# A change to a kernel

A Trainium2 kernel in raw Bass. Each change is traced through the code before it is run; then its result is given, and at the end why.

## The inputs

From the reference program:

~~~python
D_MODEL = 1024
BATCH = 1
SEQ = 512
DEPTH = 1
CHUNK = 64
SB_BLOCK = 128
SB_HEADS = 8
SB_HEAD_DIM = 64
SB_WIDTH = SB_HEADS * SB_HEAD_DIM
RET_HEADS = 8
RET_QK_DIM = 64
RET_V_DIM = 128
RET_QK_WIDTH = RET_HEADS * RET_QK_DIM
RET_V_WIDTH = RET_HEADS * RET_V_DIM
IN_COLS = 3 * SB_WIDTH + 2 * RET_QK_WIDTH + 2 * RET_V_WIDTH
N_BRANCHES = 2
ROPE_BASE = 10000.0
N_GROUPS = 4
EXPERTS_PER_GROUP = 4
N_EXPERTS = N_GROUPS * EXPERTS_PER_GROUP
TOP_K_IN_GROUP = 2
D_FF_EXPERT = 512
EPS = 1e-6
HEAD_DIM = 64
MIX_WIDTH = D_MODEL
N_HEADS_A = (MIX_WIDTH // 2) // HEAD_DIM
N_HEADS_B = (MIX_WIDTH // 2) // HEAD_DIM
D_NOPE = HEAD_DIM
D_ROPE = HEAD_DIM // 2
KV_RANK = 2 * HEAD_DIM
V_DIM = HEAD_DIM
IDX_HEADS = 8
IDX_DIM = HEAD_DIM
TOPK_MAX = 256
Q_BLOCK = 128
DILATED_PATTERNS = ((128, 1), (512, 4), (2048, 16))
CROSS_HEADS = 4
CROSS_HEAD_DIM = D_MODEL // CROSS_HEADS
MEM_TOKENS = 256
D_FF = 4 * D_MODEL
ROPE_THETA = 10000.0
NORM_EPS = 1e-6
_drawn_inputs = setup_inputs
def setup_inputs(seed=0):
    out = dict(first_inputs(seed))
    for name, value in second_inputs(seed + 1).items():
        if name != "x":
            out[name + "_2"] = value
    return out
def setup_inputs(seed=0):
    import zlib
    import numpy as np
    out = dict(_drawn_inputs(seed))
    spreads = {}
    factors = {'b_gate': 3.686,
     'ret_norm_g': 3.066,
     'b_group_router': 3.861,
     'b_expert_router': 4.508,
     'norm_mix_g_2': 3.004,
     'kv_norm_g_2': 8.0,
     'norm_cross_g_2': 8.0,
     'norm_mem_g_2': 8.0,
     'norm_mlp_g_2': 9.664,
     'norm_final_g_2': 7.425}
    for name, (base, spread) in spreads.items():
        noise = np.random.default_rng([zlib.crc32(name.encode()), seed]).standard_normal(out[name].shape)
        drawn = base * np.exp(spread * noise) if base else spread * noise
        out[name] = __import__('jax').numpy.asarray(drawn.astype(out[name].dtype))
    for name, factor in factors.items():
        out[name] = (out[name] * factor).astype(out[name].dtype)
    return out
~~~

## The kernel

This version passes the check below. Parts that the changes do not touch are left out, as marked.

~~~python
import numpy as np
import concourse.bass as bass
from concourse import mybir
F32 = mybir.dt.float32
FR = mybir.dt.float32r
I32 = mybir.dt.int32
U32 = mybir.dt.uint32
ACT = mybir.ActivationFunctionType
ALU = mybir.AluOpType
AX = mybir.AxisListType
P = 128
D = 1024
S = 512
KT = D // P
TB = S // P
# ... lines 16 to 18 left out
NG, NE = 4, 16
NR = NG + NE
FF = 512
MEM = 256
# ... lines 23 to 25 left out
FREQ_R = 16
EPS = 1e-6
BIG = 1e30
# ... lines 29 to 35 stand in the diff
COLS = {}
_at = 0
for _name, _n in [("mix", KT), ("bgate", 2 * KT), ("ret", KT), ("ffn", KT), ("end1", KT), ("mix2", KT), ("kv", 1),
# ... lines 39 to 42 left out
LAYERS = [("sb_q", 2), ("sb_k", 2), ("sb_v", 2), ("gate_sb", 4), ("sb_out", 2),
          ("ret_q", 2), ("ret_k", 2), ("ret_v", 4), ("ret_g", 4), ("gate_ret", 4), ("ret_out", 4), ("out", 4),
          ("k_mem", 4), ("v_mem", 4),
          ("keys", 2), ("q_idx", 2), ("q_nope", 2), ("q_rope", 1),
# ... lines 47 to 50 left out
FIRST_CHUNK, FIRST_TILE = {}, {}
_c = _t = 0
for _name, _n in LAYERS:
    FIRST_CHUNK[_name], FIRST_TILE[_name] = _c, _t
# ... lines 55 to 58 left out
def build(nc, d):
    BASE = 16512
    def at(name, kb, shape, dt=F32):
        return nc.alloc_sbuf_tensor_at(name, shape, dt, offset=BASE + int(kb * 1024))
    def sem(name):
        return nc.alloc_semaphore(name)
# ... lines 65 to 72 left out
    ident = at("ident", 128, [P, P])
# ... lines 74 to 76 left out
    before = at("before", 130, [P, P])
# ... lines 78 to 84 left out
    psum = nc.alloc_psum_tensor("psum", [P, 8, 512], F32)
    flat = psum[:, :, :].rearrange("p b n -> p (b n)")
    raw_landed = [sem(f"raw_landed{b}") for b in range(RING)]
    hi_ready = sem("hi_ready")
    lo_ready = sem("lo_ready")
    tile_done = sem("tile_done")
    bank_free = sem("bank_free")
    consts_landed = sem("consts_landed")
    def load_chunk(sp, c, i=0):
        if isinstance(c, int) and c >= N_CHUNKS:
            return
        if c >= RING:
            sp.wait_ge(lo_ready, c - 1 + RING * i)
        sp.dma_start(raw[c % RING][:, :], d["w_dense"][c + RING * i]).then_inc(raw_landed[c % RING], 16)
    def split_hi(act, c, tiles_before, i=0, ti=0):
        if c >= N_CHUNKS:
            return
        if c >= RING:
            act.wait_ge(tile_done, tiles_before + ti)
        act.wait_ge(raw_landed[c % RING], 16 * (c // RING + 1) + 16 * i)
        act.activation(w_hi[c % RING][:, :], raw[c % RING][:, :], ACT.Copy).then_inc(hi_ready, 1)
    def split_lo(pool, c, i=0):
        if c >= N_CHUNKS:
            return
        pool.wait_ge(hi_ready, c + 1 + RING * i)
        pool.tensor_tensor(w_lo[c % RING][:, :], raw[c % RING][:, :], w_hi[c % RING][:, :].bitcast(F32),
                           ALU.subtract).then_inc(lo_ready, 1)
# ... lines 112 to 122 left out
    def dense_sync(sp, name, after=None):
        n, k = turns(name)
        c0 = FIRST_CHUNK[name]
        def body(i):
            for b in range(k):
                load_chunk(sp, c0 + 4 + b, i)
                if after:
                    after(b)
        loop(sp, n, body)
    def dense_pool(pool, name, after=None, between=None):
        n, k = turns(name)
        c0 = FIRST_CHUNK[name]
        def body(i):
            for b in range(k):
                if after:
                    after(pool, i, b)
                split_lo(pool, c0 + 2 + b, i)
        if between:
            body(0)
            between()
# ... lines 143 to 149 stand in the diff
            act.wait_ge(bank_free, t0 + 4)
        def body(i):
            for b in range(k):
                for m in range(per if evac else 0):
                    j = per * b + m
# ... lines 155 to 165 stand in the diff
        n, k = turns(name)
        t0, per = FIRST_TILE[name], per_chunk(name)
        assert n == 1 or (k * per) % 4 == 0
        dve.wait_ge(bank_free, t0 + 4)
        def body(i):
            for j in range(k * per):
                evac(dve, i, j, (t0 + j) % 4)
        loop(dve, n, body)
    def three_pass(pe, out, lh, ll, rh, rl, first, last):
        pe.matmul(out, lh, rh, start=first, stop=False)
        pe.matmul(out, lh, rl, start=False, stop=False)
        return pe.matmul(out, ll, rh, start=False, stop=last)
# ... lines 178 to 182 left out
    def dense_pe(pe, name, ah, al, n_tok=S, kts=KT, token_major=False, between=None,
                 norm=None):
        n, k = turns(name)
        c0, t0, per = FIRST_CHUNK[name], FIRST_TILE[name], per_chunk(name)
        def body(i):
            for b in range(k):
                slot = (c0 + b) % RING
                wh = w_hi[slot][:, :].rearrange("p (m k n) -> p m k n", k=kts, n=P)
                wl = w_lo[slot][:, :].rearrange("p (m k n) -> p m k n", k=kts, n=P)
                pe.wait_ge(lo_ready, c0 + b + 1 + k * i)
                for m in range(per):
                    j = per * b + m
                    bank = (t0 + j) % 4
                    pe.wait_ge(bank_free, t0 + j + 1 + k * per * i)
                    for kt in range(kts):
                        if norm and j == 0:
                            norm.wait_split(pe, kt + 1)
                        if token_major:
                            mm = three_pass(pe, psum[:, bank, 0:2 * P], ah[:, kt, m * P:(m + 1) * P],
                                            al[:, kt, m * P:(m + 1) * P], wh[:, :, kt, :], wl[:, :, kt, :],
                                            kt == 0, kt == kts - 1)
                        else:
                            mm = three_pass(pe, psum[:, bank, 0:n_tok], wh[:, m, kt, :], wl[:, m, kt, :],
                                            ah[:, kt, 0:n_tok], al[:, kt, 0:n_tok], kt == 0, kt == kts - 1)
                    mm.then_inc(tile_done, 1)
# ... lines 208 to 214 left out
    n_squared, n_added, n_summed, n_rooted, n_inverted, n_scaled, n_high, n_low = (
        sem("norm_" + x) for x in ("squared", "added", "summed", "rooted", "inverted", "scaled", "high", "low"))
    norms = {"sums": 0, "all": 0, "split": 0}
    class Norm:
# ... lines 219 to 266 left out
        def act_split(self, act):
            if self.hi is not None:
                for kt in range(KT):
                    act.wait_ge(n_scaled, KT * self.a + kt + 1)
                    act.activation(self.hi[:, kt, :], self.y[kt % 3][:, :], ACT.Copy).then_inc(n_high, 1)
# ... lines 272 to 288 left out
        def vector_split(self, dve, ready=None):
# ... lines 290 to 293 left out
            def low(kt):
                dve.wait_ge(n_high, self.s + kt + 1)
                dve.tensor_tensor(self.lo[:, kt, :], self.y[kt % 3][:, :], self.hi[:, kt, :].bitcast(F32),
                                  ALU.subtract).then_inc(n_low, 1)
# ... lines 298 to 318 left out
        t0 = FIRST_TILE[name]
# ... lines 320 to 328 left out
    def residual_act(act, name, norm):
        c0, t0 = FIRST_CHUNK[name], FIRST_TILE[name]
# ... lines 331 to 340 left out
    x_landed = [sem(f"x_landed{g}") for g in range(4)]
# ... lines 342 to 391 left out
    z_done, log1p_steps, l_done, lm_done, c_done, w_done, wm_done, y_done, y_high, y_low = (
# ... lines 393 to 437 left out
    def sticks_vector(dve):
# ... lines 439 to 442 left out
        def low(p):
# ... lines 444 to 451 left out
    def sticks_scalar(act):
# ... lines 453 to 466 left out
        def high(p):
# ... lines 468 to 540 left out
        def move(self, sp, name, out, q, heads=4):
# ... lines 542 to 568 left out
    def gate_vector(dve):
        def gated(e, i, j, bank):
            e.wait_ge(tile_done, FIRST_TILE["sb_out"] + j + 1)
            e.tensor_tensor(mix[:, j, :], psum[:, bank, :], gate[:, j, :], ALU.mult).then_inc(bank_free, 1)
# ... lines 573 to 586 left out
    r_landed = [sem(f"decay_landed{b}") for b in range(2)]
    rs_done, rp_done, rv_done, rc_done, rsq_done, rm_done, rr_done, ri_done, ry_done = (
# ... lines 589 to 631 left out
    def retention_vector(dve):
# ... lines 633 to 641 left out
        def norm(h):
# ... lines 643 to 645 left out
            dve.scalar_tensor_tensor(out=ret_y[:, h, :], in0=ret_y[:, h, :], scalar=col("ret", h),
                                     in1=rq[2][h % 2][:, :], op0=ALU.mult, op1=ALU.mult).then_inc(ry_done, 1)
# ... lines 648 to 653 left out
    def retention_scalar(act):
        for h in range(HEADS + 1):
            if h < HEADS:
                act.wait_ge(rv_done, h + 1)
                act.activation(ret_y[:, h, :], psum[:, 6 + h % 2, :], ACT.Copy).then_inc(rc_done, 1)
                if h >= 2:
                    act.wait_ge(rm_done, h - 1)
                act.activation(rq[0][h % 2][:, :], psum[:, 6 + h % 2, :], ACT.Square).then_inc(rsq_done, 1)
            if h >= 1:
                g = h - 1
                act.wait_ge(rm_done, g + 1)
                if g >= 2:
                    act.wait_ge(ri_done, g - 1)
                act.activation(rq[1][g % 2][:, :], psum[:, 6 + g % 2, :], ACT.Sqrt, scale=1.0 / RV, bias=col("eps"))\
                   .then_inc(rr_done, 1)
# ... lines 669 to 671 left out
    g_mul, g_hi, g_lo, m_add, m_hi, m_lo = (
        sem("mix_" + n) for n in ("gated", "gated_high", "gated_low", "sum", "high", "low"))
    mem = at("mem", 176, [P, KT, MEM])
    mem_landed = sem("mem_landed")
# ... lines 676 to 682 left out
    def mix_sync(sp):
        sp.wait_ge(rv_done, HEADS)
# ... lines 685 to 690 left out
    def mix_scalar(act):
        t0, c0 = FIRST_TILE["ret_g"], FIRST_CHUNK["ret_g"]
        norm_mem.act_sum(act, lambda e, kt: e.wait_ge(mem_landed, 16), root=False)
        def high(t):
            act.wait_ge(g_mul, t + 1)
            act.activation(y_hi[:, t, :], g_tmp[t % 4][:, :], ACT.Copy).then_inc(g_hi, 1)
        act.wait_ge(bank_free, t0 + 4)
        for t in range(KT):
            act.wait_ge(tile_done, t0 + t + 1)
            if t >= 4:
                act.wait_ge(g_lo, t - 3)
            act.activation(g_tmp[t % 4][:, :], psum[:, (t0 + t) % 4, :], ACT.Silu).then_inc(bank_free, 1)
# ... lines 703 to 707 left out
        dense_act(act, "gate_ret", lambda e, i, j, bank: e.activation(
            gate2[:, bass.ds(4 * i + j, 1), :], psum[:, bank:bank + 1, :], ACT.Sigmoid,
            bias=cols[:, bass.ds(4 * i + j + COLS["bgate"] + KT, 1)]).then_inc(bank_free, 1))
        norm_mem.act_root(act)
        t0, c0 = FIRST_TILE["ret_out"], FIRST_CHUNK["ret_out"]
        for t in range(KT):
            act.wait_ge(m_add, t + 1)
            act.activation(x_hi[:, t, :], mix[:, t, :], ACT.Copy).then_inc(m_hi, 1)
# ... lines 716 to 718 left out
    def mix_vector(dve):
        dve.wait_ge(ry_done, HEADS)
        t0 = FIRST_TILE["ret_g"]
        norm_mem.vector_sum(dve, lambda e, kt: None, invert=False)
        def gated_low(t):
            dve.wait_ge(g_hi, t + 1)
            dve.tensor_tensor(y_lo[:, t, :], g_tmp[t % 4][:, :], y_hi[:, t, :].bitcast(F32), ALU.subtract)\
               .then_inc(g_lo, 1)
        for t in range(KT):
            dve.wait_ge(bank_free, t0 + t + 5)
            dve.tensor_tensor(g_tmp[t % 4][:, :], g_tmp[t % 4][:, :], ret_y[:, t, :], ALU.mult).then_inc(g_mul, 1)
# ... lines 730 to 733 left out
        t0 = FIRST_TILE["ret_out"]
        dve.wait_ge(bank_free, t0 + 4)
        def mix_low(t):
            dve.wait_ge(m_hi, t + 1)
            dve.tensor_tensor(x_lo[:, t, :], mix[:, t, :], x_hi[:, t, :].bitcast(F32), ALU.subtract).then_inc(m_lo, 1)
        for t in range(KT):
            dve.wait_ge(tile_done, t0 + t + 1)
            if t >= 4:
                dve.wait_ge(m_add, t - 3)
# ... lines 743 to 745 left out
            dve.tensor_tensor(mix[:, t, :], mix[:, t, :], m_tmp[t % 4][:, :], ALU.add).then_inc(m_add, 1)
# ... lines 747 to 750 left out
    def mix_tensor(pe):
        dense_pe(pe, "ret_g", x_hi, x_lo)
        pe.wait_ge(rr_done, HEADS)
# ... lines 754 to 758 left out
    with nc.Block() as block:
# ... lines 760 to 786 left out
        def _(pe):
            norm_qkv_tensor(pe)
            sticks_tensor(pe)
# ... lines 790 to 796 stand in the diff
    list_rows = at("list_rows", 139, [P, LISTS], I32)
    list_tokens = at("list_tokens", 139.28125, [P, LISTS], I32)
    row_col = [at(f"row_col{b}", 139.5625 + b / 32, [P, 1], I32) for b in range(2)]
    token_col = [at(f"token_col{b}", 139.625 + b / 32, [P, 1], I32) for b in range(2)]
    rounds_i = at("rounds_i", 139.6875, [P, 1], I32)
    gates2 = at("expert_gates", 139.75, [P, 2, TB])
    hn_tok = [at(f"hn_tok{b}", 160 + 4 * b, [P, D]) for b in range(2)]
# ... lines 804 to 816 left out
    eoh = small("eone", [P, 2, TB, NE])
    both = small("both", [P, TB, NE])
    edif, eexp, eden, einv = (small(n, [P, TB]) for n in ("edif", "eexp", "eden", "einv"))
    pick = small("pick", [P, 2, TB, NE])
# ... lines 821 to 823 left out
    empty = small("empty", [P, LISTS], I32)
    r_in, lg_done, tr_done, tr_read, hn_stored, gdif_done, gexp_done, edif_done, eexp_done, both_done, rank_done, \
        slot_done, slots_zero, slots_full, list_landed = (sem("route_" + n) for n in (
# ... lines 827 to 844 stand in the diff
    kc_out = at("k_mem", 80, [P, KT, MEM])
    vc_out = at("v_mem", 88, [P, MEM // P, D])
    kc_rows = nc.dram_tensor("k_mem_rows", [P, KT, MEM], F32).ap()
    vc_rows = nc.dram_tensor("v_mem_rows", [P, MEM // P, D], F32).ap()
    kv_moved = sem("kv_moved")
    with nc.Block() as block:
        @block.sync
        def _(sp):
            for t, n in ((w_router, "w_router"), (b_router, "b_router"), (ranks, "ranks"), (dest, "dest"), (empty, "empty")):
                sp.dma_start(t[tuple([slice(None)] * len(t.shape))], d[n]).then_inc(r_in, 16)
            sp.wait_ge(r_in, 80)
            sp.dma_start(slots.rearrange("(p l) o -> p (l o)", p=P), empty[:, :]).then_inc(slots_zero, 16)
            dense_sync(sp, "k_mem")
            sp.wait_ge(slots_full, 16 * 2 * TB)
# ... lines 859 to 866 stand in the diff
        @block.tensor
        def _(pe):
# ... lines 869 to 896 left out
            dense_pe(pe, "k_mem", m_high, m_low, n_tok=MEM, norm=norm_mem,
                     between=lambda: [rows(1), ranks_of_tokens(), rows(2)])
# ... lines 899 to 901 left out
        def _(act):
# ... lines 903 to 914 left out
            dense_act(act, "k_mem", lambda e, i, j, bank: e.activation(
                kc_out[:, 4 * i + j, :], psum[:, bank, 0:MEM], ACT.Copy).then_inc(bank_free, 1), between=lambda: [rows(1), rows(2)])
            act.wait_ge(gdif_done, 1)
            act.activation(gexp[:, :, :], gdif[:, :, :], ACT.Exp).then_inc(gexp_done, 1)
            act.wait_ge(edif_done, 1)
# ... lines 920 to 927 stand in the diff
            def first_best(values, top, eq, order, otop, one, nth, n):
                link(dve, dve.tensor_reduce(top, values, AX.X, ALU.max))
# ... lines 930 to 940 left out
            dve.tensor_tensor(gdif[:, :, :], gl, wide(gmax[:, :], [P, TB, NG], 2), ALU.subtract).then_inc(gdif_done, 1)
# ... lines 942 to 953 left out
            dve.tensor_tensor(edif[:, :], best[:, 1, :], best[:, 0, :], ALU.subtract).then_inc(edif_done, 1)
# ... lines 955 to 989 left out
            link(dve, dve.tensor_scalar(eden[:, :], eexp[:, :], 1.0, None, ALU.add))
            link(dve, dve.reciprocal(einv[:, :], eden[:, :]))
# ... lines 992 to 998 stand in the diff
            def fill_slots():
                pool.wait_ge(slots_zero, 16)
                pool.wait_ge(slot_done, 1)
                for k in range(2):
                    for q in range(TB):
                        pool.indirect_dma_start(
                            out=slots, out_offset=bass.IndirectOffsetOnAxis(ap=slot_i[:, k, q:q + 1].bitcast(U32), axis=0),
# ... lines 1006 to 1011 stand in the diff
                pool.wait_ge(hn_stored, 32)
                for b in range(2):
                    gather(pool, 0, b)
# ... lines 1015 to 1030 stand in the diff
        n_rounds = rounds_of(eng)
        with eng.Fori(0, n_rounds) as r:
# ... lines 1033 to 1038 stand in the diff
            sp.wait_ge(kv_moved, 32)
            sp.wait_ge(credits, 1)
            def body(n, i, r):
                for s in range(MOE_AHEAD, MOE_RING):
                    sp.wait_ge(moe_used, MOE_RING * n + s + 1)
                    sp.dma_start(ring[s][:, :], d["w_moe"][bass.ds(i, 1), s - MOE_AHEAD].rearrange("a p n -> p (a n)"))\
                      .then_inc(moe_landed[s // 2], 16)
                for s in range(MOE_AHEAD):
                    sp.wait_ge(moe_used, MOE_RING * n + MOE_RING + s + 1)
                    sp.dma_start(ring[s][:, :], d["w_moe_ahead"][bass.ds(i, 1), s].rearrange("a p n -> p (a n)"))\
                      .then_inc(moe_landed[s // 2], 16)
            n_rounds = expert_loop(sp, body)
            for s in range(MOE_AHEAD // 2):
                sp.wait_ge(moe_landed[s], n_rounds * (32 * PAIRS) + 32)
                sp.sem_inc(wait_seen, 1)
        @block.gpsimd
# ... lines 1055 to 1082 stand in the diff
            def rows_t(n, b):
                pe.wait_ge(xg_landed[b], 16 * n + 16)
                for half in range(2):
                    if b == 1:
                        pe.wait_ge(tr_ev[half], 2 * n + 1)
                    for k in range(4):
                        mm = pe.transpose(psum[:, 6 + half, k * P:(k + 1) * P],
                                          xg[b][:, (4 * half + k) * P:(4 * half + k + 1) * P], ident[:, :])
                    mm.then_inc(tr[half], 1)
# ... lines 1092 to 1123 stand in the diff
                project(n, 0, 0)
                project(n, 0, 1)
                for half in range(2):
                    pe.wait_ge(tr_ev[half], 2 * n + 2)
# ... lines 1128 to 1183 stand in the diff
    yrows_landed = [sem(f"yrows_landed{q}") for q in range(TB)]
    ys1, ys2, yt_done, yt_added = (sem("moe_sum_" + n) for n in ("first", "both", "transposed", "added"))
# ... lines 1186 to 1192 left out
    hg_done, esq_done, esum_sq, esum_done, eroot = (
        sem("end_" + n) for n in ("gained", "squared", "squares_summed", "mean", "rooted"))
    norm3 = Norm("norm3", res, g12, 154, hi=x_hi, lo=x_lo, y_kb=164, sums=False)
    norm3.rstd = r12
    with nc.Block() as block:
        @block.sync
        def _(sp):
            for q in range(TB):
# ... lines 1201 to 1208 stand in the diff
                q, half = n // 2, n % 2
                dve.wait_ge(yt_done, n + 1)
# ... lines 1211 to 1227 left out
            link(dve, dve.tensor_scalar(esum[:, :], psum[:, 5, :], EPS / D, EPS * EPS, ALU.mult, ALU.add))
            dve.scalar_tensor_tensor(out=esum[:, :], in0=psum[:, 6, :], scalar=1.0 / D, in1=esum[:, :],
                                     op0=ALU.mult, op1=ALU.add).then_inc(esum_done, 1)
            dve.wait_ge(eroot, 1)
# ... lines 1232 to 1239 stand in the diff
                    pool.wait_ge(esq_done, 2 * (q - 1))
# ... lines 1241 to 1246 stand in the diff
                act.wait_ge(yt_added, 2 * q + 2)
                if q >= 1:
                    act.wait_ge(esum_sq, 2 * q - 1)
                act.activation(esq[0][:, :, :], res[:, :, q * P:(q + 1) * P], ACT.Square).then_inc(esq_done, 1)
                act.wait_ge(hg_done, q + 1)
# ... lines 1252 to 1257 stand in the diff
            act.activation(erms[:, :], psum[:, 5, :], ACT.Sqrt, scale=1.0 / D, bias=col("eps")).then_inc(eroot, 1)
        @block.tensor
# ... lines 1260 to 1301 left out
    proj_in, kv_steps, ct_done, ct_read, ql_done, \
        ql_read, li_done, li_relu, li_added, li_masked, x1_done, wi_read, wi_turned, wi_ready, k_rotated, k_moved = (
            sem("proj_" + n) for n in (
# ... lines 1305 to 1329 left out
    def project_gpsimd(pool):
# ... lines 1331 to 1336 left out
        pool.wait_ge(lo_ready, FIRST_CHUNK["q_idx"] + 4)
# ... lines 1338 to 1353 left out
    def project_scalar(act):
# ... lines 1355 to 1369 left out
        def q_nope(e, i, j, bank):
            e.activation(q_a[0:HD, 2 * j, :], psum[0:HD, bank, :], ACT.Copy)
            e.activation(q_a[HD:P, 2 * j + 1, :], psum[HD:P, bank, :], ACT.Copy).then_inc(bank_free, 1)
# ... lines 1373 to 1380 left out
        act.activation(c_tok[:, :, :].rearrange("p q c -> p (q c)"), psum[:, 7, :], ACT.Copy).then_inc(ct_read, 1)
        for h in range(HEADS):
            r = HD * (h % 2)
            act.wait_ge(ql_done, h + 1)
            act.activation(k_a[r:r + HD, h, :], psum[r:r + HD, 4 + h % 4, :], ACT.Copy).then_inc(ql_read, 1)
# ... lines 1386 to 1393 left out
        dense_act(act, "v_b", lambda e, i, j, bank: e.activation(
            v_b[:, j % 4, 256 * (j // 4):256 * (j // 4) + 256], psum[:, bank, 0:256], ACT.Copy).then_inc(bank_free, 1))
# ... lines 1396 to 1405 left out
        for kt in range(KT // 2):
# ... lines 1407 to 1409 left out
        for kt in range(KT // 2, KT):
# ... lines 1411 to 1582 left out
    def attend_vector(dve):
        def low(p):
# ... lines 1585 to 1626 left out
    def attend_scalar(act):
        def high(p):
# ... lines 1629 to 1701 left out
    def cross_stage_scalar(act):
# ... lines 1703 to 1719 left out
        def high(t):
# ... lines 1721 to 1730 left out
    def cross_stage_vector(dve):
# ... lines 1732 to 1745 left out
        def low(t):
# ... lines 1747 to 1809 left out
    f_squared, f_high, f_low, stored = sem("mlp_squared"), sem("mlp_high"), sem("mlp_low"), sem("stored")
# ... lines 1811 to 1824 left out
    def mlp_scalar(act):
        norm_mlp.act_split(act)
        for name in ORDER:
            t0, c0, g = FIRST_TILE[name], FIRST_CHUNK[name], int(name[-1])
# ... lines 1829 to 1843 left out
    def mlp_vector(dve):
        def low(g, t):
            dve.wait_ge(f_high, KT * g + t + 1)
            dve.wait_ge(f_squared, KT * g + t + 1)
            dve.tensor_tensor(f_lo[g % 2][:, t, :], f_sq[t % 2][:, :], f_hi[g % 2][:, t, :].bitcast(F32),
                              ALU.subtract).then_inc(f_low, 1)
# ... lines 1850 to 1904 left out
def _chunks(w, kts=KT):
    k, n = w.shape
    per = CHUNK_COLS // (kts * P)
# ... lines 1908 to 1916 left out
def _layout(v):
# ... lines 1918 to 1928 left out
    parts = {
# ... lines 1930 to 1934 left out
        "keys": np.concatenate([
            w_in2[:, o2[2]:o2[3]],
            _pad(np.concatenate([w_in2[:, o2[5] + ki], w_in2[:, o2[3] + kr], w_in2[:, o2[6]:o2[7]]], axis=1), P),
            _pad(np.concatenate([w_in2[:, o2[5] + ki_swapped], w_in2[:, o2[3] + kr_swapped]], axis=1), 2 * P)], axis=1),
        "q_idx": w_in2[:, o2[4] + rh],
        "q_b": w_in2[:, o2[7] + rh], "k_b": w_in2[:, o2[8] + rh], "v_b": w_in2[:, o2[9]:o2[10]],
        "out2": a["w_out_2"][0], "q_cross": a["w_q_cross_2"][0], "k_mem": wkv[:, :D], "v_mem": wkv[:, D:],
        "o_cross": a["w_o_cross_2"][0],
    }
    for g in range(4):
        parts[f"up{g}"] = wu[:, g * D:(g + 1) * D]
        parts[f"down{g}"] = wd[g * D:(g + 1) * D, :]
    w_dense = np.concatenate([_chunks(parts[n], 4 if n == "sb_out" else KT) for n, _ in LAYERS])
    assert w_dense.shape[0] == N_CHUNKS
# ... lines 1949 to 1955 stand in the diff
    params = np.concatenate([_cols(a["norm_mix_g"]), _cols(a["b_gate"]), _cols(a["ret_norm_g"]), _cols(a["norm_ffn_g"]),
                             _cols(a["norm_final_g"]),
                             _cols(a["norm_mix_g_2"]), _cols(a["kv_norm_g_2"]), _cols(a["norm_cross_g_2"]),
                             _cols(a["norm_mem_g_2"]), _cols(a["norm_mlp_g_2"]), _cols(a["norm_final_g_2"]),
                             np.full((P, 1), EPS, f32)], axis=1)
    pos = np.arange(S, dtype=f32)
    def angle(n):
        inv = np.power(f32(10000.0), -np.arange(n, dtype=f32) / f32(n)).astype(f32)
        return (pos[None, :] * inv[np.arange(P) % n][:, None]).astype(f32).astype(np.float64)
# ... lines 1965 to 1985 left out
    return {
# ... lines 1987 to 1990 left out
        "w_router": np.ascontiguousarray(small.reshape(KT, P, NR).transpose(1, 0, 2)),
        "b_router": np.ascontiguousarray(np.broadcast_to(
# ... lines 1993 to 1995 left out
        "ident": np.eye(P, dtype=f32), "neg_tri": -(i[:, None] >= i[None, :]).astype(f32),
        "before": (i[:, None] < i[None, :]).astype(f32),
        "cos64": np.cos(angle(FREQ)).astype(f32), "sin64": np.sin(angle(FREQ)).astype(f32),
        "cos32": np.cos(angle(FREQ_R)).astype(f32), "sin32": np.sin(angle(FREQ_R)).astype(f32),
        "cos_k": cos_k.astype(f32), "sin_k": sin_k.astype(f32),
        "decay": decay.astype(f32), "dil_bias": dil_bias.astype(f32), "causal": causal.astype(f32),
# ... lines 2002 to 2008 stand in the diff
    from concourse.bass_utils import run_bass_kernel_spmd as _run
    nc = _bacc.Bacc("TRN2", target_bir_lowering=False, num_devices=1)
# ... lines 2011 to 2019 left out
~~~

## The check

Each version is built for the chip and then run in the instruction-level simulator with its race detector on. The run must end, and the outputs must be finite and agree with the reference within bounds. A version can fail by a data race, a semaphore race, a deadlock, NaN or inf, wrong values, a read of memory that it has not written, or a refusal by the build. The simulator fills memory that was never written with NaN and refuses most reads of bytes that still belong to an earlier tile.

## Change 1, to the kernel above

~~~diff
--- before.py
+++ after.py
@@ -29,7 +29,8 @@
 CHUNK_COLS = 2048
 RING = 2
 MOE_RING = 12
-MOE_AHEAD = 4
+MOE_AHEAD = 6
+MOE_HI = 4
 PAIRS = NE // 2
 SEG = {512: 0, 384: 512, 128: 896, 256: 1024}
 SPAN = 1280
@@ -143,7 +144,7 @@
             body(1)
         else:
             loop(pool, n, body)
-    def dense_act(act, name, evac=None, between=None):
+    def dense_act(act, name, evac=None, between=None, ahead=True):
         n, k = turns(name)
         c0, t0, per = FIRST_CHUNK[name], FIRST_TILE[name], per_chunk(name)
         if evac and t0:
@@ -155,11 +156,15 @@
                     act.wait_ge(tile_done, t0 + 1 + j + k * per * i)
                     act.wait_ge(consts_landed, N_CONSTS)
                     evac(act, i, j, (t0 + j) % 4)
-                split_hi(act, c0 + 2 + b, t0 + per * (b + 1), i, k * per * i)
+                if ahead or i < n - 1:
+                    split_hi(act, c0 + 2 + b, t0 + per * (b + 1), i, k * per * i)
         if between:
             body(0)
             between()
             body(1)
+        elif not ahead:
+            for i in range(n):
+                body(i)
         else:
             loop(act, n, body)
     def dense_vector(dve, name, evac):
@@ -790,7 +795,7 @@
             gate_tensor(pe)
             retention_tensor(pe)
             mix_tensor(pe)
-    LISTS = NE * TB + 2
+    LISTS = NE * TB + 4
     hn_rows = nc.dram_tensor("hn_rows", [S, D], F32).ap()
     slots = nc.dram_tensor("slots", [P * LISTS, 1], I32).ap()
     expert_rows = nc.dram_tensor("expert_rows", [2 * S + P, D], F32).ap()
@@ -827,18 +832,24 @@
             "in", "logits", "transposed", "rows_read", "rows_stored", "gdif", "gexp", "edif", "eexp", "both", "ranks",
             "slots", "zero", "full", "landed"))
     hn_half = [sem(f"route_rows_stored{b}") for b in range(2)]
-    ring = [at(f"moe_w{s}", (48 + 8 * s) if s < 8 else (144 + 8 * (s - 8)), [P, CHUNK_COLS]) for s in range(MOE_RING)]
+    RAW_KB = (48, 56, 64, 72, 188, 196, 16, 24, 32, 40, 80, 88)
+    HI_KB = (96, 104, 144, 152)
+    ring = [at(f"moe_w{s}", RAW_KB[s], [P, CHUNK_COLS]) for s in range(MOE_RING)]
+    ring_lo = [at(f"moe_lo{s}", RAW_KB[s], [P, CHUNK_COLS], FR) for s in range(MOE_RING)]
+    ring_hi = [at(f"moe_hi{s}", HI_KB[s], [P, CHUNK_COLS], FR) for s in range(MOE_HI)]
     xg = [at(f"moe_x{b}", 176 + 4 * b, [P, D]) for b in range(2)]
     moe_landed = [sem(f"moe_landed{s}") for s in range(MOE_RING // 2)]
     xg_landed = [sem(f"moe_x_landed{b}") for b in range(2)]
     col_done, wait_seen, tokens_ready = sem("moe_column"), sem("moe_wait_seen"), sem("route_tokens")
     def gather(pool, n, b):
+        columns = 2 * n + b + 3 if isinstance(n, int) else 4 * (n - 2) + 2 * b + 7
         pool.tensor_copy(token_col[b][:, :], list_tokens[:, bass.ds(2 * n + b, 1)]).then_inc(col_done, 1)
-        pool.wait_ge(col_done, 4 * n + b + 1)
+        pool.wait_ge(col_done, columns)
         pool.sem_inc(wait_seen, 1)
         pool.indirect_dma_start(
             out=xg[b][:, :], out_offset=None, in_=hn_rows,
-            in_offset=bass.IndirectOffsetOnAxis(ap=token_col[b][:, :].bitcast(U32), axis=0))\
+            in_offset=bass.IndirectOffsetOnAxis(ap=token_col[b][:, :].bitcast(U32), axis=0),
+            bounds_check=S - 1, oob_is_err=False)\
             .then_inc(xg_landed[b], 16)
     def wide(ap, shape, axis):
         return ap.unsqueeze(axis).to_broadcast(shape)
@@ -859,8 +870,6 @@
             sp.dma_start(list_rows[:, :], slots.rearrange("(p l) o -> p (l o)", p=P)).then_inc(list_landed, 16)
             for s in range(MOE_AHEAD):
                 sp.dma_start(ring[s][:, :], d["w_moe_ahead"][PAIRS - 1, s]).then_inc(moe_landed[s // 2], 16)
-            for b in range(RING):
-                load_chunk(sp, FIRST_CHUNK["v_mem"] + 4 + b)
             sp.wait_ge(bank_free, FIRST_TILE["v_mem"] + KT + 4)
             sp.dma_start(kc_rows, kc_out[:, :, :]).then_inc(kv_moved, 16)
             sp.dma_start(vc_rows, vc_out[:, :, :]).then_inc(kv_moved, 16)
@@ -920,8 +929,8 @@
             act.activation(eexp[:, :], edif[:, :], ACT.Exp).then_inc(eexp_done, 1)
             rows(3)
             dense_act(act, "v_mem", lambda e, i, j, bank: e.activation(
-                vc_out[:, j % 2, bass.ds(512 * i + 256 * (j // 2), 256)], psum[:, bank, 0:256], ACT.Copy)
-                .then_inc(bank_free, 1))
+                vc_out[:, j % 2, 512 * i + 256 * (j // 2):512 * i + 256 * (j // 2) + 256], psum[:, bank, 0:256],
+                ACT.Copy).then_inc(bank_free, 1), ahead=False)
             act.wait_ge(hn_stored, 32)
         @block.vector
         def _(dve):
@@ -992,7 +1001,7 @@
             link(dve, dve.tensor_tensor(gates2[:, 0, :], einv[:, :], pg[:, :], ALU.mult))
             link(dve, dve.tensor_tensor(gates2[:, 1, :], gates2[:, 0, :], eexp[:, :], ALU.mult))
             dve.wait_ge(list_landed, 16)
-            dve.tensor_scalar(list_tokens[:, :], list_rows[:, :], S - 1, None, ALU.bitwise_and)\
+            dve.tensor_scalar(list_tokens[:, :], list_rows[:, :], 3 * S - 1, None, ALU.bitwise_and)\
                .then_inc(tokens_ready, 1)
         @block.gpsimd
         def _(pool):
@@ -1006,6 +1015,9 @@
                             in_=dest[:, k, q:q + 1], in_offset=None).then_inc(slots_full, 16)
             dense_pool(pool, "k_mem", between=fill_slots)
             def first_rows():
+                for b in range(2):
+                    pool.memset(xg[b][:, :], 0.0).then_inc(col_done, 1)
+                pool.wait_ge(col_done, 2)
                 pool.wait_ge(tokens_ready, 1)
                 for b in range(2):
                     pool.wait_ge(hn_half[b], 16)
@@ -1015,16 +1027,19 @@
             first_rows()
             for b in range(RING):
                 split_lo(pool, FIRST_CHUNK["v_mem"] + 2 + b)
-    xt = [at(f"moe_xt{b}", 184 + 4 * b, [P, KT, P]) for b in range(2)]
+    xt_hi = [at(f"moe_xt_hi{b}", 160 + 4 * b, [P, KT, P], FR) for b in range(2)]
+    xt_lo = [at(f"moe_xt_lo{b}", 8 + 4 * b, [P, KT, P], FR) for b in range(2)]
     hid = [at(f"moe_h{b}", 140 + 2 * b, [P, FF]) for b in range(2)]
-    hidt = [at(f"moe_ht{b}", 192 + 2 * b, [P, FF // P, P]) for b in range(2)]
-    yo = [at(f"moe_y{b}", 196 + 4 * b, [P, D]) for b in range(2)]
+    hidt_hi = [at(f"moe_ht_hi{b}", 168 + 2 * b, [P, FF // P, P], FR) for b in range(2)]
+    hidt_lo = [at(f"moe_ht_lo{b}", 172 + 2 * b, [P, FF // P, P], FR) for b in range(2)]
+    yo = [at(f"moe_y{b}", 4 * b, [P, D]) for b in range(2)]
     y_stored = [sem(f"moe_y_stored{b}") for b in range(2)]
     tr = [sem(f"moe_x_transposed{b}") for b in range(2)]
-    tr_ev = [sem(f"moe_x_read{b}") for b in range(2)]
-    moe_used, y_free, silu_done, h_ready, ht_done, ht_read, yy_done, yy_read, credits = (
-        sem("moe_" + n) for n in ("used", "y_free", "silu", "hidden", "hidden_t", "hidden_t_read", "down",
-                                  "down_read", "credits"))
+    tr_high = sem("moe_x_high")
+    tr_ev = [sem(f"moe_x_low{b}") for b in range(2)]
+    moe_high, moe_low, moe_used, y_free, silu_done, h_ready, ht_done, ht_high, ht_read, yy_read, credits = (
+        sem("moe_" + n) for n in ("high", "low", "used", "y_free", "silu", "hidden", "hidden_t", "hidden_t_high",
+                                  "hidden_t_low", "down_read", "credits"))
     def rounds_of(eng):
         return eng.value_load(rounds_i[0:1, 0:1], min_val=1, max_val=TB)
     def expert_loop(eng, body):
@@ -1033,6 +1048,10 @@
             with eng.Fori(0, PAIRS) as i:
                 body(r * PAIRS + i, i, r)
         return n_rounds
+    nc.clear_and_free_semaphores([
+        z_done, log1p_steps, l_done, lm_done, c_done, w_done, wm_done, y_done, y_high, y_low,
+        rs_done, rp_done, rv_done, rc_done, rsq_done, rm_done, rr_done, ri_done, ry_done,
+        g_mul, g_hi, g_lo, m_add, m_hi, m_lo, *r_landed, *x_landed])
     with nc.Block() as block:
         @block.sync
         def _(sp):
@@ -1055,28 +1074,32 @@
         def _(pool):
             def body(n, i, r):
                 for b in range(2):
-                    pool.wait_ge(tr[1], 2 * n + b + 1)
+                    pool.wait_ge(tr[1], 2 * n + b + 3)
                     pool.sem_inc(wait_seen, 1)
+                    gather(pool, n + 2, b)
                     pool.tensor_copy(row_col[b][:, :], list_rows[:, bass.ds(2 * n + b, 1)]).then_inc(col_done, 1)
-                for b in range(2):
-                    gather(pool, n + 1, b)
-                for b in range(2):
+                    pool.wait_ge(col_done, 4 * n + 2 * b + 8)
                     pool.wait_ge(yy_read, 4 * n + 2 * b + 4)
                     pool.sem_inc(wait_seen, 1)
                     pool.indirect_dma_start(
                         out=expert_rows, in_=yo[b][:, :], in_offset=None,
-                        out_offset=bass.IndirectOffsetOnAxis(ap=row_col[b][:, :].bitcast(U32), axis=0))\
+                        out_offset=bass.IndirectOffsetOnAxis(ap=row_col[b][:, :].bitcast(U32), axis=0),
+                        bounds_check=2 * S - 1, oob_is_err=False)\
                         .then_inc(y_stored[b], 16)
+                for b in range(2):
                     pool.wait_ge(y_stored[b], 16 * n + 16)
                     pool.sem_inc(y_free, 1)
+            for b in range(2):
+                pool.wait_ge(tr[1], b + 1)
+                pool.sem_inc(wait_seen, 1)
+                gather(pool, 1, b)
             n_rounds = expert_loop(pool, body)
             for b in range(2):
-                pool.wait_ge(xg_landed[b], n_rounds * (16 * PAIRS) + 16)
+                pool.wait_ge(xg_landed[b], n_rounds * (16 * PAIRS) + 32)
                 pool.sem_inc(wait_seen, 1)
         @block.tensor
         def _(pe):
             pe.sem_inc(moe_used, MOE_RING)
-            pe.sem_inc(ht_read, 1)
             pe.sem_inc(yy_read, 2)
             pe.sem_inc(y_free, 2)
             pe.sem_inc(credits, 1)
@@ -1092,32 +1115,29 @@
             def project(n, b, m):
                 for kt in range(KT):
                     s = 4 * b + 2 * m + kt // 4
-                    if kt == 0:
-                        pe.wait_ge(moe_landed[s // 2], 32 * n + 32)
-                    mm = pe.matmul(psum[:, 2 * b + m, :], xt[b][:, kt, :],
-                                   ring[s][:, (kt % 4) * FF:(kt % 4 + 1) * FF], start=(kt == 0), stop=(kt == KT - 1))
-                    if kt == 3:
+                    cols512 = slice((kt % 4) * FF, (kt % 4 + 1) * FF)
+                    if kt % 4 == 0:
+                        pe.wait_ge(moe_low, MOE_RING * n + s + 1)
+                    mm = three_pass(pe, psum[:, 2 * b + m, :], xt_hi[b][:, kt, :], xt_lo[b][:, kt, :],
+                                    ring_hi[s % MOE_HI][:, cols512], ring_lo[s][:, cols512], kt == 0, kt == KT - 1)
+                    if kt % 4 == 3:
                         mm.then_inc(moe_used, 1)
-                mm.then_inc(moe_used, 1)
             def hidden_t(n, b):
                 pe.wait_ge(h_ready, 2 * n + b + 1)
-                pe.wait_ge(ht_read, 2 * n + b + 1)
                 for k in range(4):
-                    mm = pe.transpose(psum[:, 6, k * P:(k + 1) * P], hid[b][:, k * P:(k + 1) * P], ident[:, :])
+                    mm = pe.transpose(psum[:, 2 * b, k * P:(k + 1) * P], hid[b][:, k * P:(k + 1) * P], ident[:, :])
                 mm.then_inc(ht_done, 1)
             def down(n, b, half):
                 if half == 0:
-                    pe.wait_ge(ht_read, 2 * n + b + 2)
-                    pe.wait_ge(moe_landed[4 + b], 32 * n + 32)
+                    pe.wait_ge(ht_read, 2 * n + b + 1)
+                s = 8 + 2 * b + half
+                pe.wait_ge(moe_low, MOE_RING * n + s + 1)
                 pe.wait_ge(yy_read, 4 * n + 2 * b + half + 1)
                 for k in range(4):
-                    mm = pe.matmul(psum[:, 4 + half, :], hidt[b][:, k, :],
-                                   ring[8 + 2 * b + k // 2][:, (k % 2) * D + half * 512:(k % 2) * D + half * 512 + 512],
-                                   start=(k == 0), stop=(k == 3))
-                if half == 0:
-                    mm.then_inc(yy_done, 1)
-                else:
-                    mm.then_inc(moe_used, 2)
+                    cols512 = slice(k * FF, (k + 1) * FF)
+                    mm = three_pass(pe, psum[:, 4 + half, :], hidt_hi[b][:, k, :], hidt_lo[b][:, k, :],
+                                    ring_hi[s % MOE_HI][:, cols512], ring_lo[s][:, cols512], k == 0, k == 3)
+                mm.then_inc(moe_used, 1)
             def body(n, i, r):
                 for half in range(2):
                     pe.wait_ge(tr_ev[half], 2 * n + 1)
@@ -1128,56 +1148,116 @@
                 project(n, 1, 0)
                 hidden_t(n, 0)
                 project(n, 1, 1)
+                rows_t(n + 1, 0)
                 down(n, 0, 0)
                 hidden_t(n, 1)
                 down(n, 0, 1)
-                pe.wait_ge(ht_read, 2 * n + 3)
-                rows_t(n + 1, 0)
+                rows_t(n + 1, 1)
                 down(n, 1, 0)
-                rows_t(n + 1, 1)
                 down(n, 1, 1)
             for b in range(2):
                 rows_t(0, b)
             expert_loop(pe, body)
         @block.scalar
         def _(act):
-            def rows_t(n, b):
-                act.wait_ge(tr[0], 2 * n + b + 1)
-                act.activation(xt[b][:, 0:4, :].rearrange("p k n -> p (k n)"), psum[:, 6, :], ACT.Copy)\
-                   .then_inc(tr_ev[0], 1)
+            def split_chunk(n, s):
+                act.wait_ge(moe_landed[s // 2], 32 * n + 32)
+                act.wait_ge(moe_used, MOE_RING * n + MOE_RING - MOE_HI + s + 1)
+                act.activation(ring_hi[s % MOE_HI][:, :], ring[s][:, :], ACT.Copy).then_inc(moe_high, 1)
+            def rows_high(n, b):
+                for half in range(2):
+                    act.wait_ge(tr[half], 2 * n + b + 1)
+                    act.activation(xt_hi[b][:, 4 * half:4 * half + 4, :].rearrange("p k n -> p (k n)"),
+                                   psum[:, 6 + half, :], ACT.Copy).then_inc(tr_high, 1)
+            def silu(n, b):
+                act.wait_ge(moe_used, MOE_RING * (n + 1) + 4 * b + 2)
+                act.activation(hid[b][:, :], psum[:, 2 * b, :], ACT.Silu).then_inc(silu_done, 1)
+            def hidden_high(n, b):
+                act.wait_ge(ht_done, 2 * n + b + 1)
+                act.activation(hidt_hi[b][:, :, :].rearrange("p k n -> p (k n)"), psum[:, 2 * b, :], ACT.Copy)\
+                   .then_inc(ht_high, 1)
+            def read_down(n, b, half):
+                if half == 0:
+                    act.wait_ge(y_free, 2 * n + b + 1)
+                act.wait_ge(moe_used, MOE_RING * (n + 1) + 8 + 2 * b + half + 1)
+                act.activation(yo[b][:, half * 512:half * 512 + 512], psum[:, 4 + half, :], ACT.Copy)\
+                   .then_inc(yy_read, 1)
             def body(n, i, r):
-                for b in range(2):
-                    act.wait_ge(moe_used, MOE_RING * (n + 1) + 4 * b + 4)
-                    act.activation(hid[b][:, :], psum[:, 2 * b, :], ACT.Silu).then_inc(silu_done, 1)
-                for b in range(2):
-                    for half in range(2):
-                        if b == 1:
-                            rows_t(n + 1, half)
-                        if half == 0:
-                            act.wait_ge(y_free, 2 * n + b + 1)
-                            act.wait_ge(yy_done, 2 * n + b + 1)
-                        else:
-                            act.wait_ge(moe_used, MOE_RING * (n + 1) + 2 * b + 10)
-                        act.activation(yo[b][:, half * 512:half * 512 + 512], psum[:, 4 + half, :], ACT.Copy)\
-                           .then_inc(yy_read, 1)
-            for b in range(2):
-                rows_t(0, b)
+                split_chunk(n, 3)
+                split_chunk(n, 4)
+                silu(n, 0)
+                split_chunk(n, 5)
+                split_chunk(n, 6)
+                split_chunk(n, 7)
+                split_chunk(n, 8)
+                hidden_high(n, 0)
+                split_chunk(n, 9)
+                silu(n, 1)
+                split_chunk(n, 10)
+                split_chunk(n, 11)
+                rows_high(n + 1, 0)
+                read_down(n, 0, 0)
+                hidden_high(n, 1)
+                split_chunk(n + 1, 0)
+                read_down(n, 0, 1)
+                split_chunk(n + 1, 1)
+                rows_high(n + 1, 1)
+                read_down(n, 1, 0)
+                split_chunk(n + 1, 2)
+                read_down(n, 1, 1)
+            act.preload_act_table_set("silu_and_others")
+            split_chunk(0, 0)
+            rows_high(0, 0)
+            split_chunk(0, 1)
+            rows_high(0, 1)
+            split_chunk(0, 2)
             expert_loop(act, body)
         @block.vector
         def _(dve):
-            def rows_t(n, b):
-                dve.wait_ge(tr[1], 2 * n + b + 1)
-                dve.tensor_copy(xt[b][:, 4:8, :].rearrange("p k n -> p (k n)"), psum[:, 7, :]).then_inc(tr_ev[1], 1)
+            def low_chunk(n, s):
+                dve.wait_ge(moe_high, MOE_RING * n + s + 1)
+                dve.tensor_tensor(ring_lo[s][:, :], ring[s][:, :], ring_hi[s % MOE_HI][:, :].bitcast(F32),
+                                  ALU.subtract).then_inc(moe_low, 1)
+            def rows_low(n, b):
+                for half in range(2):
+                    dve.wait_ge(tr_high, 4 * n + 2 * b + half + 1)
+                    dve.tensor_tensor(xt_lo[b][:, 4 * half:4 * half + 4, :].rearrange("p k n -> p (k n)"),
+                                      psum[:, 6 + half, :],
+                                      xt_hi[b][:, 4 * half:4 * half + 4, :].rearrange("p k n -> p (k n)").bitcast(F32),
+                                      ALU.subtract).then_inc(tr_ev[half], 1)
+            def gated(n, b):
+                dve.wait_ge(silu_done, 2 * n + b + 1)
+                dve.wait_ge(moe_used, MOE_RING * (n + 1) + 4 * b + 4)
+                dve.tensor_tensor(hid[b][:, :], hid[b][:, :], psum[:, 2 * b + 1, :], ALU.mult).then_inc(h_ready, 1)
+            def hidden_low(n, b):
+                dve.wait_ge(ht_high, 2 * n + b + 1)
+                dve.tensor_tensor(hidt_lo[b][:, :, :].rearrange("p k n -> p (k n)"), psum[:, 2 * b, :],
+                                  hidt_hi[b][:, :, :].rearrange("p k n -> p (k n)").bitcast(F32), ALU.subtract)\
+                   .then_inc(ht_read, 1)
             def body(n, i, r):
-                for b in range(2):
-                    dve.wait_ge(silu_done, 2 * n + b + 1)
-                    dve.tensor_tensor(hid[b][:, :], hid[b][:, :], psum[:, 2 * b + 1, :], ALU.mult).then_inc(h_ready, 1)
-                    dve.wait_ge(ht_done, 2 * n + b + 1)
-                    dve.tensor_copy(hidt[b][:, :, :].rearrange("p k n -> p (k n)"), psum[:, 6, :]).then_inc(ht_read, 1)
-                for b in range(2):
-                    rows_t(n + 1, b)
-            for b in range(2):
-                rows_t(0, b)
+                low_chunk(n, 3)
+                low_chunk(n, 4)
+                low_chunk(n, 5)
+                low_chunk(n, 6)
+                gated(n, 0)
+                low_chunk(n, 7)
+                low_chunk(n, 8)
+                hidden_low(n, 0)
+                low_chunk(n, 9)
+                low_chunk(n, 10)
+                gated(n, 1)
+                low_chunk(n, 11)
+                rows_low(n + 1, 0)
+                hidden_low(n, 1)
+                low_chunk(n + 1, 0)
+                low_chunk(n + 1, 1)
+                rows_low(n + 1, 1)
+                low_chunk(n + 1, 2)
+            low_chunk(0, 0)
+            rows_low(0, 0)
+            low_chunk(0, 1)
+            rows_low(0, 1)
+            low_chunk(0, 2)
             expert_loop(dve, body)
     yrow = [[at(f"yrow{k}{q}", 144 + 4 * (4 * k + q), [P, D]) for q in range(TB)] for k in range(2)]
     ysum = at("ysum", 176, [P, TB, D])
@@ -1201,8 +1281,10 @@
                 for k in range(2):
                     sp.dma_start(yrow[k][q][:, :], expert_rows[k * S + q * P:k * S + (q + 1) * P, :])\
                       .then_inc(yrows_landed[q], 16)
+                if q < RING:
+                    load_chunk(sp, FIRST_CHUNK["keys"] + q)
             for b in range(RING):
-                load_chunk(sp, FIRST_CHUNK["v_mem"] + 6 + b)
+                load_chunk(sp, FIRST_CHUNK["keys"] + 2 + b)
         @block.vector
         def _(dve):
             def add(n):
@@ -1232,8 +1314,6 @@
             link(dve, dve.reciprocal(r12[:, :], r12_inv[:, :]))
         @block.gpsimd
         def _(pool):
-            for b in range(RING):
-                split_lo(pool, FIRST_CHUNK["v_mem"] + 4 + b)
             for q in range(TB):
                 pool.wait_ge(yt_added, 2 * q + 2)
                 if q >= 2:
@@ -1241,6 +1321,8 @@
                 pool.tensor_tensor(hg[q % 2][:, :, :], res[:, :, q * P:(q + 1) * P],
                                    wide(cols[:, COLS["end1"]:COLS["end1"] + KT], [P, KT, P], 2), ALU.mult)\
                     .then_inc(hg_done, 1)
+                if q < RING:
+                    split_lo(pool, FIRST_CHUNK["keys"] + q)
         @block.scalar
         def _(act):
             for q in range(TB):
@@ -1252,6 +1334,8 @@
                 if q >= 1:
                     act.wait_ge(esum_sq, 2 * q)
                 act.activation(esq[1][:, :, :], hg[q % 2][:, :, :], ACT.Square).then_inc(esq_done, 1)
+                if q < RING:
+                    split_hi(act, FIRST_CHUNK["keys"] + q, FIRST_TILE["keys"])
             norm3.warm_up(act)
             act.wait_ge(esum_done, 1)
             act.activation(r12_inv[:, :], esum[:, :], ACT.Sqrt).then_inc(eroot, 1)
@@ -1949,7 +2033,7 @@
     def expert(w, k, n):
         return w[0].reshape(NE, 2, k // 256, P, n).transpose(0, 1, 3, 2, 4).reshape(NE, 2, P, CHUNK_COLS)
     ge, ue = expert(a["w_exp_gate"], D, FF), expert(a["w_exp_up"], D, FF)
-    de = expert(a["w_exp_down"], FF, D)
+    de = a["w_exp_down"][0].reshape(NE, 4, P, 2, FF).transpose(0, 3, 2, 1, 4).reshape(NE, 2, P, CHUNK_COLS)
     gu = np.concatenate([ge, ue], axis=1).reshape(PAIRS, 8, P, CHUNK_COLS)
     w_moe = np.concatenate([gu, de.reshape(PAIRS, 4, P, CHUNK_COLS)], axis=1)
     f32 = np.float32
@@ -2002,7 +2086,7 @@
         "ranks": np.broadcast_to(np.concatenate([4.0 - np.arange(4), 16.0 - np.arange(16), np.arange(16)]),
                                  (P, 36)).astype(f32),
         "dest": (np.arange(2)[None, :, None] * S + np.arange(TB)[None, None, :] * P + i[:, None, None]).astype(np.int32),
-        "empty": np.broadcast_to(2 * S + i[:, None], (P, NE * TB + 2)).astype(np.int32),
+        "empty": np.broadcast_to(2 * S + i[:, None], (P, NE * TB + 4)).astype(np.int32),
     }
 def kernel(**inputs):
     import concourse.bacc as _bacc
~~~

### Trace

1. Hunks in order.
 - MOE_AHEAD becomes 6 and MOE_HI = 4 is new.
 - `dense_act` gains `ahead`.
 - LISTS becomes 68.
 - The expert ring moves to RAW_KB, with `ring_lo` aliasing the raw slots and `ring_hi` at HI_KB.
 - `gather` gets a new column count and a bounds check.
 - The early v_mem+4 and +5 loads leave the routing block. v_mem evacuation is unrolled, the token mask becomes 1535, and `xg` is zeroed.
 - The xt/hidt/yo buffers are split and moved, and semaphores are added and freed.
 - The gpsimd, tensor, scalar and vector expert bodies are rewritten.
 - The block after the expert block loads and splits the `keys` chunks, and the host re-lays the down weights and sizes `empty`.

2. `ahead=False`: is a chunk lost? For v_mem n=2, k=2. At i=0, `split_hi(act, c0 + 2 + b, ...)` covers v_mem+2 and +3; i=1 is skipped. Pool's `split_lo(pool, FIRST_CHUNK["v_mem"] + 2 + b)` still matches. The next chunks are `keys`, split in the block after the expert block by `split_hi(act, FIRST_CHUNK["keys"] + q, FIRST_TILE["keys"])` and `split_lo`. The load of keys+0 waits for lo_ready keys-1, already reached. The load of keys+2 waits for keys+1, supplied by pool at q=0. The act and pool calls come in the same q order, and SP loads precede them. The counts line up with the later waits on `keys`.

3. Lists. 68 int32 are 272 bytes; `list_tokens` begins 288 bytes after `list_rows` and ends at 139.547, below 139.5625. The last gather is n+2 = 33, b=1, column 67, inside 68. How `slot_i` uses the width is not printed.

4. Mask 3*S-1 = 1535 clears bit 9. `dest` values 0..1023 map to 0..511; `empty` values 1024+p stay above S-1 and are skipped. Could a skipped row be unwritten? `pool.memset(xg[b][:, :], 0.0)` writes all of it, and `pool.wait_ge(col_done, 2)` precedes the DMA. Scatter keeps rows up to 1023, so all 2S rows are still written.

5. Does the memset hit `mem`, also at 176 KB? Pool gets there after `split_lo` of v_mem chunks 0 and 1, whose `split_hi` waited for k_mem tiles. Those tiles waited on `norm.wait_split(pe, kt + 1)` for every kt. The reads of `mem` for that norm precede the splits, so they are ordered.

6. col_done by hand: memsets 1, 2; gather 0 waits 3, 4; gather 1 waits 5, 6. Body n=0: gather(2,0) waits 4*0+0+7 = 7, row copy 8, gather(2,1) 9, row copy 10. n=1 begins at 11 = 4*1+7. Exact. `xg_landed` ends at 16*(N+2), matching the final `+ 32`.

7. `xg` and `token_col` reuse: gather(n+2,b) waits for tr[1] at 2n+b+3, which is rows_t(n+1,b), and that itself waited for landing 16(n+1)+16. `row_col` and `yo` are reused after `pool.wait_ge(y_stored[b], 16 * n + 16)` and y_free.

8. Weight ring. PE uses chunks in order: project s = 0..7, down s = 8,9,10,11, one `moe_used` each, starting at 12. `split_chunk` waits 12n+s+9, which is 12 plus the use of global chunk g-4, the previous holder of s % 4. For s=0..3 at n=0 the values are 9..12, met by the initial 12. SP reloads slot s at 12n+s+1 or 12n+12+s+1, after the use of that chunk. PE waited on `moe_low`, so the raw read, high write and low write all precede reuse. `ring_lo` is an in-place subtract over `ring`, element on element.

9. moe_landed is shared by two chunks, and act now waits on it for each. Could the reload of an even slot confuse the odd wait? Act already saw 32n+32 on the even wait, which requires both loads, so the second wait carries no new order.

10. Early loads of slots 4 and 5 at 188..204 KB happen while v_mem runs. The end is 16512 + 204*1024 = 225408 bytes, below 229376. What else lives there while v_mem runs is in left-out lines. Slots 6..9 and `yo`, `xt_lo` (0..48 KB) are written only in the expert block; slots 10 and 11 overlay kc_out and vc_out, closed by `sp.wait_ge(kv_moved, 32)`.

11. PSUM. Bank 2b: project, then silu read, then hidden_t after `h_ready`, then act high and vector low in sequence through `ht_high`. project(n+1,b,0) follows down(n,b,0), which waited ht_read 2n+b+1. Bank 2b+1 is read by `gated` before h_ready. Banks 6 and 7: rows_t b=1 waits tr_ev 2n+1; rows_t(n+1,0) follows the 2n+2 waits. Vector reads after `tr_high`, index 4n+2b+half+1. Banks 4 and 5: yy_read starts at 2; down(0,1,0) waits 3, after the first read_down. No pair shares a bank unordered, as the Trainium skill's PSUM page demands.

12. SBUF reuse: xt_hi[0] for n+1 is written after rows_t(n+1,0), behind project(n,1,1) on PE, where the TensorE page says matmuls complete in program order. `hid` is rewritten only after n+1 uses. hidt is rewritten after hidden_t(n+1,b), behind down(n,b).

13. Deadlock walk, trip n. Act split 4 needs use of chunk 0, low from the previous tail. Silu 0 needs chunk 1. Splits 5, 6, 7 need 1, 2, 3; chunk 3 is low first. Vector gated 0 needs use 4. Split 8 needs chunk 4; hidden_t 0 then runs. Split 9 needs 5, silu 1 needs 6 uses, splits 10 and 11 need chunks 6 and 7. Vector's low 7..11 follow those. rows_t(n+1,0) needs a gather issued one trip before. Split (n+1,0) needs chunk 8, used by down(n,0,0); (n+1,1) needs 9; (n+1,2) needs 10, used by down(n,1,0), placed before it. SP's loads for n+1 wait on chunks 0..5 of n. The start works too: the vector's rows_low(0,0) frees rows_t(0,1). On the last trip three split chunks have no user, and SP waits for landings of slots 0..5. No cycle.

14. Operands. Both matmul inputs are float32r written by activation or subtract with that type. Vector has one PSUM input per instruction. Host down layout becomes [expert, half, p, k, 512], matching `s = 8 + 2*b + half` and `k * FF`. Gate and up chunks are unchanged.

15. `clear_and_free_semaphores` stands between blocks. Every printed wait on a listed name is in the first block's functions. Whether it has an internal barrier, and `preload_act_table_set`'s accepted names, are not printed; the Trainium skill does not say.

16. Weighing: no fault is found in counts, banks or aliases. The riskiest access is the in-place low chunk with a four-slot `ring_hi`, closed by `act.wait_ge(moe_used, MOE_RING * n + MOE_RING - MOE_HI + s + 1)`. Residual risks are the early writes at 188..204 KB and the semaphore clearing. A pass is forecast.

Verdict before the run: it passes the check (chance of passing: 75 in 100).

### Result

The version passed the check. It also gave the right result on a Trainium2 chip.

## Why change 1 passed

A near version deadlocked:

~~~text
DeadlockException: Deadlock detected!
simulate(): machine quiescent with 24 timeline(s) still parked — deadlock:
  core 0 I-11441: parked on SemWait { wait: SyncWait { sync_type: semaphore, id: 191, ant_name: Some("moe_used"), wait_mode: sem_ge_reg, wait_value: None, wait_reg: Some("SP_tmp_4558") }, receive_overhead_ns: 0 }
  core 0 I-4675: parked on SemWait { wait: SyncWait { sync_type: semaphore, id: 178, ant_name: Some("moe_column"), wait_mode: sem_ge_reg, wait_value: None, wait_reg: Some("Pool_tmp_4672") }, receive_overhead_ns: 8 }
[cut]
~~~

From that version to this one (the hunks that bear on the fault; 3 others are left out):

~~~diff
--- before.py
+++ after.py
@@ -843,6 +843,7 @@
     col_done, wait_seen, tokens_ready = sem("moe_column"), sem("moe_wait_seen"), sem("route_tokens")
     def gather(pool, n, b):
+        columns = 2 * n + b + 3 if isinstance(n, int) else 4 * (n - 2) + 2 * b + 7
         pool.tensor_copy(token_col[b][:, :], list_tokens[:, bass.ds(2 * n + b, 1)]).then_inc(col_done, 1)
-        pool.wait_ge(col_done, 4 * n + b + 3)
+        pool.wait_ge(col_done, columns)
         pool.sem_inc(wait_seen, 1)
         pool.indirect_dma_start(
@@ -1074,12 +1075,9 @@
             def body(n, i, r):
                 for b in range(2):
-                    pool.wait_ge(tr[1], 2 * n + b + 1)
+                    pool.wait_ge(tr[1], 2 * n + b + 3)
                     pool.sem_inc(wait_seen, 1)
-                    gather(pool, n + 1, b)
-                for b in range(2):
-                    pool.wait_ge(y_stored[b], 16 * n + 16)
-                    pool.sem_inc(y_free, 1)
+                    gather(pool, n + 2, b)
                     pool.tensor_copy(row_col[b][:, :], list_rows[:, bass.ds(2 * n + b, 1)]).then_inc(col_done, 1)
-                for b in range(2):
+                    pool.wait_ge(col_done, 4 * n + 2 * b + 8)
                     pool.wait_ge(yy_read, 4 * n + 2 * b + 4)
                     pool.sem_inc(wait_seen, 1)
@@ -1089,12 +1087,14 @@
                         bounds_check=2 * S - 1, oob_is_err=False)\
                         .then_inc(y_stored[b], 16)
+                for b in range(2):
+                    pool.wait_ge(y_stored[b], 16 * n + 16)
+                    pool.sem_inc(y_free, 1)
             for b in range(2):
-                pool.sem_inc(y_stored[b], 16)
+                pool.wait_ge(tr[1], b + 1)
+                pool.sem_inc(wait_seen, 1)
+                gather(pool, 1, b)
             n_rounds = expert_loop(pool, body)
             for b in range(2):
-                pool.wait_ge(y_stored[b], n_rounds * (16 * PAIRS) + 16)
-                pool.sem_inc(wait_seen, 1)
-            for b in range(2):
-                pool.wait_ge(xg_landed[b], n_rounds * (16 * PAIRS) + 16)
+                pool.wait_ge(xg_landed[b], n_rounds * (16 * PAIRS) + 32)
                 pool.sem_inc(wait_seen, 1)
         @block.tensor
~~~

The easiest break was the count on `col_done` in the Pool loop. In the printed code only Pool increments `col_done`, so a Pool wait on it can only be met by increments issued before it on that queue.

In the passing version, two memsets give 2. The gathers for trips 0 and 1 stand outside the loop, copying to 3, 4, 5, 6 against `2 * n + b + 3`. In the loop each gather is followed by one row copy: at n=0, 7, 8, 9, 10 against `4 * (n - 2) + 2 * b + 7`, where the `n` of `gather` is the trip plus 2, and `4 * n + 2 * b + 8`; n=1 starts at 11.

The near version waited for `4 * n + b + 3` but issued `gather(pool, n + 1, b)` ahead of the row copies. After the first two gathers the count is 4; gather(1, 0) adds one, 5, and waits for 7. The missing copies stand behind that wait. The message fits this: a Pool instruction is parked on `moe_column` with a register value, so inside the loop. The parked `moe_used` wait on SP is likely a consequence: without that gather `rows_t(n + 1, 0)` never gets its rows and the uses stop.

In the original kernel the row copies came first: 3 and 4, then 5 against `4 * n + b + 1` = 5.

The trace in hindsight. Step 6 decided it: its values 3 to 10, then 11, match the copies exactly, and 16*(N+2) matches the final wait. Step 13 adds that `rows_t(n+1,0)` needs a gather from one trip earlier, which the two gathers before the loop supply. The weighing put `ring_hi` first, while the near version broke at the count closed in step 6.

Step 2 takes n=2, k=2 from `turns`, and step 5 the reads of `mem`, from left-out lines. Steps 10 and 15 left open the early writes at 188 to 204 KB, the clearing and the table preload; the check passed and the chip result was right, so they did no harm in those runs.

To carry over. When copies that increment one semaphore are reordered or moved ahead of a loop, recount each wait's value against the increments issued before it on that queue, for the calls before the loop and the first two trips.
